# A change to a kernel

A Trainium2 kernel in raw Bass. Each change is traced through the code before it is run; then its result is given, and at the end why.

## The inputs

From the reference program:

~~~python
D_MODEL = 1024
BATCH = 1
SEQ = 512
DEPTH = 2
N_A_LAYERS = DEPTH // 2
N_B_LAYERS = DEPTH - N_A_LAYERS
EPS = 1e-6
CHUNK = 128
A_WIDTH = 2 * D_MODEL
A_GROUP_WIDTH = 256
A_GROUPS = A_WIDTH // A_GROUP_WIDTH
HEAD_DIM = 128
DILATED_GROUPS = ((128, 1), (512, 4), (2048, 16))
N_GROUPS = len(DILATED_GROUPS)
Q_HEADS_PER_GROUP = D_MODEL // HEAD_DIM
KV_HEADS_PER_GROUP = 2
Q_PER_KV = Q_HEADS_PER_GROUP // KV_HEADS_PER_GROUP
N_Q_HEADS = N_GROUPS * Q_HEADS_PER_GROUP
N_KV_HEADS = N_GROUPS * KV_HEADS_PER_GROUP
B_WIDTH = Q_HEADS_PER_GROUP * HEAD_DIM
BAND = 128
DEPTH_2 = 1
HEAD_DIM_2 = 64
FOX_HEADS = 8
DIFF_HEADS = 4
FOX_WIDTH = FOX_HEADS * HEAD_DIM_2
DIFF_WIDTH = DIFF_HEADS * 2 * HEAD_DIM_2
MIX_WIDTH = FOX_WIDTH + DIFF_WIDTH
IN_WIDTH = 3 * FOX_WIDTH + FOX_HEADS + 3 * DIFF_WIDTH
D_FF = ((8 * D_MODEL // 3 + 255) // 256) * 256
BLOCK_Q = 128
_drawn_inputs = setup_inputs
def setup_inputs(seed=0):
    out = dict(first_inputs(seed))
    for name, value in second_inputs(seed + 1).items():
        if name != "x":
            out[name + "_2"] = value
    return out
def setup_inputs(seed=0):
    import zlib
    import numpy as np
    out = dict(_drawn_inputs(seed))
    spreads = {}
    factors = {'a_ada_b': 8.0,
     'a_norm_g': 4.894,
     'a_sgu_g': 8.0,
     'a_b_spatial': 8.0,
     'kv_ada_b': 8.0,
     'kv_norm_g': 8.0,
     'k_norm_g': 8.0,
     'b_ada_b': 8.0,
     'b_norm_g': 8.0,
     'b_q_norm_g': 8.0,
     'ln1_g_2': 42.424,
     'ln2_g_2': 42.761,
     'b_f_2': 192.487,
     'fox_qk_g_2': 59.235,
     'diff_qk_g_2': 64.0,
     'diff_lam_2': 3.196,
     'diff_norm_g_2': 200.0}
    for name, (base, spread) in spreads.items():
        noise = np.random.default_rng([zlib.crc32(name.encode()), seed]).standard_normal(out[name].shape)
        drawn = base * np.exp(spread * noise) if base else spread * noise
        out[name] = __import__('jax').numpy.asarray(drawn.astype(out[name].dtype))
    for name, factor in factors.items():
        out[name] = (out[name] * factor).astype(out[name].dtype)
    return out
~~~

## The kernel

This version passes the check below. Parts that the changes do not touch are left out, as marked.

~~~python
import math
import numpy as np
import concourse.bass as bass
from concourse import mybir
from concourse.alu_op_type import AluOpType as ALU
F32 = mybir.dt.float32
F32R = mybir.dt.float32r
ACT = mybir.ActivationFunctionType
AX = mybir.AxisListType.X
P = 128
TOK = 512
TB = TOK // P
# ... lines 13 to 38 left out
ROWS = [("whole", w) for w in range(W_GU1 + FF_GROUPS[0][2])]
# ... lines 40 to 113 left out
def program(nc, d):
    base = 16512
    top = [base]
    def at(name, shape, off, dt=F32):
        return nc.alloc_sbuf_tensor_at(name, shape, dt, offset=off)
# ... lines 119 to 230 left out
    c_rows = [at(f"c_rows{kind}", [P, 4, TOK], big + (24 + 16 * kind) * KB) for kind in range(2)]
    c_row = [c_rows[n % 2][:, n // 2, :] for n in range(8)]
    c_masked = [at(f"c_masked{n}", [P, TOK], big + (32 + 16 * (n % 2) + 2 * (n // 2)) * KB) for n in range(8)]
    cum_dram = nc.dram_tensor("cum_rows", (8, TOK), F32, kind="Internal").ap()
# ... lines 235 to 315 left out
    fgate_act, fgate_dve, c_masked_done, dist_scaled = sem("fgate_act"), sem("fgate_dve"), sem("c_masked_done"), sem("dist_scaled")
    cum_stored, c_row_loaded = sem("cum_stored"), sem("c_row_loaded")
    qk2_done, s2_freed, max2_part, exp2_done = sem("qk2_done"), sem("s2_freed"), sem("max2_part"), sem("exp2_done")
    inv2_done, p2_ready, turn2_done, pt2_done, pv2_done = sem("inv2_done"), sem("p2_ready"), sem("turn2_done"), sem("pt2_done"), sem("pv2_done")
# ... lines 320 to 334 left out
    UNITS2 = [(kind, qb) for qb in range(TB) for kind in (2, 0, 1)]
# ... lines 336 to 366 left out
    def s_reads(u):
        before = sum(2 if kind == 2 else 1 for kind, qb in UNITS2[:u])
        return before, before % 2
    block = nc.Block()
    with block:
        @block.sync
        def _(sp):
# ... lines 374 to 476 left out
            def tail_load(n):
                used = FF_GROUPS[2][1] * 256 if n >= ROW_OF["whole", W_DOWN[2]] else 2048
                src = weights[bass.ds(n, 1), :, 0:used].rearrange("a p n -> p (a n)")
                kind, before = ROWS[n - 2]
                if kind == "whole":
# ... lines 482 to 537 left out
        def _(act):
# ... lines 539 to 809 left out
            def spread_load():
                act.wait_ge(cum_stored, 16)
                for kind in range(2):
                    rows = cum_dram.rearrange("(a k) t -> k a t", k=2)[kind]
                    act.dma_start(c_rows[kind][:, :, :], rows.partition_broadcast(P)).then_inc(c_row_loaded, 16)
# ... lines 815 to 823 left out
            for t in range(1, 5):
# ... lines 825 to 827 left out
                for u in range(12):
# ... lines 829 to 835 left out
                    kind, qb = UNITS2[u]
                    width = (qb + 1) * P
                    sets = 2 if kind == 2 else 1
# ... lines 839 to 992 left out
        def _(dve):
# ... lines 994 to 1410 left out
                    z_gate(2)
                    dve.wait_ge(acc_freed, 2 * W_OUTB - 16)
            head(0, 0, None, None, False, True)
            head(1, 1, 0, None, True, True)
            head(2, 0, 0, 0, True, True)
            with dve.Fori(2, QH // 2) as i:
                head(2 * i - 1, 1, i - 1, i - 2, True, True)
                head(2 * i, 0, i - 1, i - 1, True, True)
            head(QH - 1, 1, QH // 2 - 1, QH // 2 - 2, True, True)
            head(QH, 0, QH // 2 - 1, QH // 2 - 1, True, False)
            head_output(QH + 1, 1)
            head_rest(QH + 1, 1, QH // 2 - 1)
            gain(3, SCALE_1, G_LN1, 2)
            shift_split(1, SHIFT_1)
            nc.vector.memset(gate_one[:, :], 1.0).then_inc(fgate_dve, 1)
            for c in range(4):
                w = W_OUTB + c
                if c == 3:
                    dve.wait_ge(wfhi_done, 1)
                    nc.vector.tensor_tensor(wf_lo[:, :, 0:8], wf_raw[:, :, :], f32(wf_hi[:, :, 0:8]), ALU.subtract).then_inc(wflo_done, 1)
                for half in range(2):
                    update_x(2 * c + half, G[2 * (w % 2) + half][:, :], GATE_B, 2 * w + half + 1, 1, True)
                    if 0 < 2 * c + half < KT - 1:
                        x_rest(1, 2 * c + half - 1)
                if c < 3:
                    to_lo(*divmod(w + 2, 2))
            x_rest(1, KT - 2)
            u, par = divmod(W_Q2 + 1, 2)
            hi, lo = weights_at(u, par)
            dve.wait_ge(gate_hi_half, 1)
            ge(dve, lo_done, 2 * u + par - 2)
            nc.vector.tensor_tensor(lo[:, 0:1024], w_raw[par][:, 0:1024], f32(hi[:, 0:1024]), ALU.subtract)
            dve.wait_ge(hi_done, 2 * u + par - 1)
            nc.vector.tensor_tensor(lo[:, 1024:2048], w_raw[par][:, 1024:2048], f32(hi[:, 1024:2048]), ALU.subtract).then_inc(lo_done, 1)
            x_rest(1, KT - 1)
            x_norm(N_X2, 3, 1)
            h_split(3, SHIFT_1, False)
            shift_sum(1, 1)
            rescale(2, G[0][:, :], 2 * W_Q2 + 1)
            square_rest(31, sq_hi_2, sq[0], sq_lo_2)
            dve.wait_ge(fgate_act, 1)
            nc.vector.tensor_scalar(gate_min[:, :], T0[0:8, :], bf_col[:, :], 0.0, ALU.add, ALU.min).then_inc(fgate_dve, 1)
            dve.wait_ge(bias_ready, 2)
            dve.wait_ge(acc_freed, 2 * W_Q2 - 15)
            shifted(qk[0][0][:, :], pre[2][:, :], w_shift[:, 0:1], gains[:, 1:2], 3)
            to_lo(*divmod(W_Q2 + 2, 2))
            scale_first(norm2(0, 0), qk[0][0][:, :], qk[0][0][:, :], 1.0)
            newton(norm2(0, 0), 64)
            square_rest(32, sq_hi_2, sq[0], sq_lo_2)
            scale_last(norm2(0, 0), qk[0][0][:, :])
            dve.wait_ge(fgate_act, 3)
            dve.wait_ge(fgate_dve, 2)
            nc.vector.tensor_tensor(gate_log[:, :], gate_ln[:, :], gate_min[:, :], ALU.subtract).then_inc(fgate_dve, 1)
            dve.wait_ge(fgate_dve, 3)
            nc.vector.tensor_tensor_scan(cum[:, :], gate_one[:, :], gate_log[:, :], 0.0, ALU.mult, ALU.add).then_inc(fgate_dve, 1)
            def fox_rest(a):
                dve.wait_ge(mhi_done, 2 * a + 1)
                nc.vector.tensor_tensor(m_lo[:, a, :], AD[:, :], f32(m_hi[:, a, :]), ALU.subtract).then_inc(mlo_done, 1)
            def diff_first(a):
                scale_first(norm_d(a), d_out[:, :], T1[:, :], gains[:, 5:6]).then_inc(diff_freed, 1)
            def diff_last(a):
                newton(norm_d(a), P)
                scale_last(norm_d(a), d_out[:, :])
            def rest2(k):
                square_rest(k - N_2 + 31, sq_hi_2, sq[0], sq_lo_2)
            def diff_rest(a):
                dve.wait_ge(mhi_done, 2 * a + 2)
                nc.vector.tensor_tensor(m_lo[:, 4 + a, :], d_out[:, :], f32(m_hi[:, 4 + a, :]), ALU.subtract).then_inc(mlo_done, 1)
            def least(out, score, bias, start, value):
                return nc.vector.tensor_tensor_reduce(out, score, bias, -1.0, start, ALU.add, ALU.min, value)
            def mask_rows(a):
                mask = consts[:, K_MASK:K_MASK + P].unsqueeze(1).broadcast_to([P, TB, P])
                for kind in range(2):
                    nc.vector.tensor_tensor(c_masked[2 * a + kind][:, :].rearrange("p (b k) -> p b k", b=TB),
                                            c_row[2 * a + kind].rearrange("p (b k) -> p b k", b=TB), mask, ALU.add)\
                        .then_inc(c_masked_done, 1)
            def logits2(n):
                a, u = divmod(n, 12)
                kind, qb = UNITS2[u]
                width = (qb + 1) * P
                before, first = s_reads(u)
                sets = 2 if kind == 2 else 1
                dve.wait_ge(qk2_done, n + 1)
                if kind == 1 and n > 2:
                    dve.wait_ge(turn2_done, n - 2)
                if kind == 2:
                    dve.wait_ge(dist_scaled, a)
                    for e in range(2):
                        least(s_2[n % 3][:, e, 0:width], G[2 + (first + e) % 2][:, 0:width], consts[:, K_DIST + TOK - width:K_DIST + TOK],
                              FAR, stat2[:, 0, n % 2, e:e + 1]).then_inc(s2_freed, 1)
                else:
                    s, score, head = s_2[n % 3][:, 0, :], G[2 + first], 2 * a + kind
                    below, own = slice(0, width - P), slice(width - P, width)
                    start = FAR
                    if qb > 0:
                        start = stat2[:, 0, n % 2, 1:2]
                        least(s[:, below], score[:, below], c_row[head][:, below], FAR, start).then_inc(max2_part, 1)
                    dve.wait_ge(c_masked_done, head + 1)
                    if qb > 0:
                        dve.wait_ge(max2_part, 6 * a + sum(1 for k, b in UNITS2[:u + 1] if k < 2 and b > 0))
                    least(s[:, own], score[:, own], c_masked[head][:, own], start, stat2[:, 0, n % 2, 0:1]).then_inc(s2_freed, 1)
            def weights2(n):
                a, u = divmod(n, 12)
                kind, qb = UNITS2[u]
                width = (qb + 1) * P
                sets = 2 if kind == 2 else 1
                dve.wait_ge(exp2_done, n + 1)
                i0 = 20 * a + u + sum(2 for e in UNITS2[:u] if e[0] == 2)
                nc.vector.reciprocal(stat2[:, 2, n % 2, 0:sets], stat2[:, 1, n % 2, 0:sets]).then_inc(inv2_done, 1)
                dve.wait_ge(inv2_done, i0 + 1)
                p1 = s_2[n % 3][:, 0, 0:width]
                if kind < 2:
                    nc.vector.tensor_scalar(p1, p1, stat2[:, 2, n % 2, 0:1], None, ALU.mult).then_inc(p2_ready, 1)
                else:
                    nc.vector.tensor_scalar(p1, p1, stat2[:, 2, n % 2, 0:1], None, ALU.mult).then_inc(inv2_done, 1)
                    nc.vector.tensor_tensor(lam_inv[:, 0:1], stat2[:, 2, n % 2, 1:2], neg_lam[:, :], ALU.mult).then_inc(inv2_done, 1)
                    dve.wait_ge(inv2_done, i0 + 3)
                    stt(p1, s_2[n % 3][:, 1, 0:width], lam_inv[:, 0:1], p1, ALU.mult, ALU.add).then_inc(p2_ready, 1)
            def head_normed(mi, bank):
                scale_first(norm2(0, mi), qk[0][mi][:, :], bank[:, :], gains[:, 1 + mi:2 + mi]).then_inc(acc_freed, 1)
                if mi == 2:
                    rest2(norm2(0, 3))
                newton(norm2(0, mi), 64)
                scale_last(norm2(0, mi), qk[0][mi][:, :])
            def v2_copy(t, half):
                dve.wait_ge(mm_done, 2 * (W_Q2 + 3 * t) + half + 5)
                nc.vector.tensor_copy(v_2[t % 2][:, 2 * half:2 * half + 2, :], G[half][:, :].rearrange("p (t n) -> p t n", t=2))\
                    .then_inc(acc_freed, 1)
            head_normed(1, G[1])
            rest2(norm2(0, 2))
            to_lo(*divmod(W_Q2 + 3, 2))
            head_normed(2, G[2])
            head_normed(3, G[3])
            for half in range(2):
                v2_copy(0, half)
            dve.wait_ge(c_row_loaded, 32)
            mask_rows(0)
            for t in range(1, 5):
                w0 = W_Q2 + 3 * t
                a = t - 1
                project = t < 4
                for u in range(13):
                    n = 12 * a + u
                    if not project and u == 1:
                        rest2(norm_d(a - 1))
                    if u < 12:
                        logits2(n)
                        if project and u in (4, 6, 8):
                            rest2(norm2(t, u // 2 - 1))
                        if n >= 1:
                            weights2(n - 1)
                    if project and a >= 1 and u == 0:
                        rest2(norm_d(a - 1))
                    if project and u == 2:
                        rest2(norm2(t, 0))
                    if project and u == 10:
                        dve.wait_ge(s2_freed, 16 * a + s_reads(10)[0])
                        nc.vector.tensor_scalar(consts[:, K_DIST:K_DIST + TOK], consts[:, K_DIST:K_DIST + TOK], SLOPES_D[t] / SLOPES_D[a], None,
                                                ALU.mult).then_inc(dist_scaled, 1)
                        mask_rows(t)
                    if project and u in (2, 12):
                        to_lo(*divmod(w0 + (1 if u == 2 else 3), 2))
                    if a >= 1 and u == (1 if project else 2):
                        diff_first(a - 1)
                    if a >= 1 and u == (1 if project else 5):
                        diff_last(a - 1)
                    if a >= 1 and project and u == 4:
# ... lines 1578 to 1759 left out
        def _(pe):
# ... lines 1761 to 2117 left out
            for kt in range(KT):
                h_ready(3, kt)
                gates = split(T0[:, :], lambda kt: (wf_hi[:, kt, :], wf_lo[:, kt, :], h_hi[:, kt, :], h_lo[:, kt, :]), KT, (kt,))
                last = columns(G[1][:, :], W_Q2 % 2, 1, KT, h_hi, h_lo_of, (kt,))
            gates.then_inc(fg_done, 1)
            last.then_inc(mm_done, 1)
            def scores2(n):
                a, u = divmod(n, 12)
                kind, qb = UNITS2[u]
                if kind == 1:
                    return
                before, first = s_reads(u)
                for e in range(2):
                    if 16 * a + before + e >= 2:
                        pe.wait_ge(s2_freed, 16 * a + before + e - 1)
                    half = slice(64 * e, 64 * e + 64)
                    score = mm(G[2 + e][:, 0:(qb + 1) * P], qk[a % 2][kind][half, P * qb:P * qb + P], qk[a % 2][kind + 1][half, 0:(qb + 1) * P],
                               True, True)
                    if kind == 0 or e == 1:
                        score.then_inc(qk2_done, 1)
            def turn2(n):
                pe.wait_ge(p2_ready, n + 1)
                ge(pe, pt2_done, n)
                for b in range(UNITS2[n % 12][1] + 1):
                    turned = nc.tensor.transpose(T0[:, P * b:P * b + P], s_2[n % 3][:, 0, P * b:P * b + P], ident)
                turned.then_inc(turn2_done, 1)
            def values2(n):
                a, u = divmod(n, 12)
                kind, qb = UNITS2[u]
                if kind == 0:
                    return
                pe.wait_ge(pt2_done, n + 1)
                if u == 2:
                    ge(pe, mlo_done, 2 * a - 1)
                if u == 0:
                    pe.wait_ge(acc_freed, 2 * (W_Q2 + 3 * a) - 10)
                    if a > 0:
                        pe.wait_ge(diff_freed, a)
                q = slice(P * qb, P * qb + P)
                for b in range(qb + 1):
                    s = slice(P * b, P * b + P)
                    if kind == 2:
                        last = mm(T1[:, q], v_2[a % 2][:, b, P:2 * P], pt_2[n % 3][:, s], b == 0, b == qb)
                    else:
                        for e in range(2):
                            half = slice(64 * e, 64 * e + 64)
                            last = mm(AD[half, q], v_2[a % 2][:, b, half], pt_2[(n - 1 + e) % 3][:, s], b == 0, b == qb)
                last.then_inc(pv2_done, 1 if kind == 2 else 2)
            def m_lo_of(kt):
                return m_lo[:, kt, :]
            for mi in (2, 3):
                pe.wait_ge(lo_done, W_Q2)
                for kt in range(KT):
                    last = columns(G[mi][:, :], (W_Q2 + 1) % 2, mi % 2, KT, h_hi, h_lo_of, (kt,))
                    if kt == 1:
                        head_squares(norm2(0, mi - 2), half_r)
                last.then_inc(mm_done, 1)
            pe.wait_ge(lo_done, W_Q2 + 1)
            for mi in (4, 5):
                pe.wait_ge(acc_freed, 2 * W_Q2 + mi - 19)
                for tb in range(2):
                    if (mi, tb) == (5, 0):
                        rows(G[1][:, 0:256], W_Q2 % 2, 2, 0, 256, range(4))
                        head_squares(norm2(0, 3), half_r)
                        last = rows(G[1][:, 0:256], W_Q2 % 2, 2, 0, 256, range(4, KT))
                    else:
                        last = rows(G[mi % 2][:, 256 * tb:256 * tb + 256], W_Q2 % 2, 2 * (mi - 4) + tb, 0, 256)
                    if (mi, tb) == (4, 0):
                        head_squares(norm2(0, 2), half_r)
                last.then_inc(mm_done, 1)
            for t in range(1, 5):
                w0 = W_Q2 + 3 * t
                a = t - 1
                project = t < 4
                for u in range(12):
                    n = 12 * a + u
                    if u == 0:
                        pe.wait_ge(acc_freed, 2 * w0 - 18)
                        pe.wait_ge(rstd_done, norm2(a, 3) + 1)
                    if 3 < n <= 36 and u % 3 == 0:
# ... lines 2198 to 2208 stand in the diff
                    if project:
                        mi, w = u // 2, w0 + u // 4
                        par = w % 2
                        if u % 4 == 0:
                            pe.wait_ge(lo_done, w - 1)
                        if u == 10 or (u % 2 == 0 and mi < 5):
                            pe.wait_ge(acc_freed, 2 * w0 + mi - 17)
                        for part in range(2):
                            if mi < 4:
                                kt0 = 4 * (u % 2) + 2 * part
                                last = columns(G[mi % 2][:, :], par, mi % 2, KT, h_hi, h_lo_of, (kt0, kt0 + 1))
                            else:
                                last = rows(G[mi % 2][:, 256 * (u % 2):256 * (u % 2) + 256], par, u - 8, 0, 256, range(4 * part, 4 * part + 4))
                        if u % 2 == 1:
                            last.then_inc(mm_done, 1)
                        if u in (2, 4, 6, 8):
                            head_squares(norm2(t, u // 2 - 1), half_r)
                    if t == 4:
                        half = u % 2
                        if u < 2:
                            pe.wait_ge(lo_done, W_OUT2 - 1)
                            pe.wait_ge(acc_freed, 2 * W_OUT2 + half - 17)
                        pe.wait_ge(mlo_done, (4, 4, 4, 4, 5, 6)[u // 2])
                        columns(G[half][:, :], W_OUT2 % 2, half, KT, m_hi, m_lo_of, ((0, 4, 1, 5, 2, 6)[u // 2],))
                    if a >= 1 and u == (0 if project else 1):
                        head_squares(norm_d(a - 1), ones_r)
            turn2(46)
            values2(45)
            turn2(47)
            def last_values():
                head_squares(norm_d(3), ones_r)
                values2(47)
            pe.wait_ge(s2_freed, 64)
            output(W_OUT2, m_hi, m_lo_of, mlo_done, (3, 7), (0, 1, 4, 5), last_values)
            def gu_lo_of(kt):
                return gu_lo[:, kt, :]
            raw_chunk(2, W_GU1, 2, xg_hi, xg_lo_of, 2 * W_GU1 - 19, 3, N_X3)
            chunk_ready(W_GU1 // 2, 1)
            for half in range(2):
                pe.wait_ge(acc_freed, 2 * W_GU1 + half - 17)
            for kt in range(KT):
                h_ready(4, kt)
                for half in range(2):
                    last = columns(G[2 + half][:, :], 1, half, KT, h_hi, h_lo_of, (kt,))
                    if kt == KT - 1:
                        last.then_inc(mm_done, 1)
            for f in range(2, FF_GROUPS[0][2]):
                w = W_GU1 + f
                chunk_ready(*divmod(w, 2))
                for half in range(2):
                    if f == 2:
                        pe.wait_ge(acc_freed, 2 * w + half - 19)
                    else:
                        pe.wait_ge(gu_done, f - 1)
                    columns(G[2 * (w % 2) + half][:, :], w % 2, half, KT, h_hi, h_lo_of).then_inc(mm_done, 1)
            def product(i, j, out, h, k, t, start, stop):
                pe.wait_ge(part_lo_done, PART_AT[i, j])
                wh, wl = [slot_of(tiles, j).rearrange("p (k n) -> p k n", k=4) for tiles in (fast_hi, fast_lo)]
                a_hi, a_lo = quarter(h[0], k, t), quarter(h[1], k, t)
                for n in range(4):
                    for m, (w_part, a_part) in enumerate(((wh, a_hi), (wh, a_lo), (wl, a_hi))):
                        last = nc.tensor.matmul(out, w_part[:, n, :], a_part[:, n, :], start=start and n + m == 0, stop=stop and n + m == 5,
                                                skip_group_check=not start)
                last.then_inc(product_done, 1)
            def x_bank(i):
                return X_BANK[i % 2][:, 0:256]
            def y_bank(i):
                return Y_BANK[i % 2][:, 0:256]
            def fast_1(i):
                ge(pe, silu_second, i - 1)
                product(i, B11, x_bank(i), (h_hi, h_lo), 0, 0, True, True)
            def fast_2(i):
                if i >= 2:
                    pe.wait_ge(gate_first_done, i - 1)
                product(i, B21, Z_BANK[i % 2][:, 0:256], (h_hi, h_lo), 1, 0, True, True)
            def fast_3(i):
                pe.wait_ge(half_5_out, i + 1)
                pe.wait_ge(form_lo_done, 4)
                product(i, B22, y_bank(i), (f_hi, f_lo), 1, 0, False, True)
            def fast_4(i):
# ... lines 2289 to 2409 left out
    arrays.update(weights=weights, ada=np.stack(ada[FIRST_MODS:]), ada_first=ada_first, vecs=np.concatenate(rows, axis=0).T, tiles=tiles, blocks=blocks,
                  x=src["x"][0].T.reshape(KT, P, TOK).transpose(1, 0, 2),
                  spatial=src["a_w_spatial"][0].transpose(2, 0, 1), forget=w_in_2[:, :, 1536:1544])
    return {f"in_{name}": np.ascontiguousarray(a) for name, a in arrays.items()}
def kernel(**inputs):
# ... lines 2415 to 2418 left out
    d = {n[3:]: nc.dram_tensor(n, a.shape, mybir.dt.from_np(a.dtype), kind="ExternalInput").ap() for n, a in arrays.items()}
    d["out"] = nc.dram_tensor("out", (P, KT, TOK), F32, kind="ExternalOutput").ap()
# ... lines 2421 to 2423 left out
~~~

## The check

Each version is built for the chip and then run in the instruction-level simulator with its race detector on. The run must end, and the outputs must be finite and agree with the reference within bounds. A version can fail by a data race, a semaphore race, a deadlock, NaN or inf, wrong values, a read of memory that it has not written, or a refusal by the build. The simulator fills memory that was never written with NaN and refuses most reads of bytes that still belong to an earlier tile.

## Change 1, to the kernel above

~~~diff
--- before.py
+++ after.py
@@ -2198,11 +2198,14 @@
                         values2(n - 4)
                     if project or u < 2:
                         scores2(n)
+                    if not project and u in (2, 5, 8):
+                        values2(n - 3)
+                        scores2(n + 1)
                     if n >= 2:
                         turn2(n - 2)
-                    if not project and u in (2, 5, 6, 8, 9):
+                    if not project and u in (6, 9):
                         scores2(n + 1)
-                    if n >= 3 and not (project and u % 3 == 2):
+                    if n >= 3 and u % 3 != 2 or u == 11 and not project:
                         values2(n - 3)
                     if not project and u == 3:
                         scores2(n + 1)
~~~

### Trace

1. The diff is one hunk in the PE unit loop.
   - At t=4, u in (2,5,8), `values2(n - 3)` and `scores2(n + 1)` now stand before `turn2(n - 2)`. They touch AD, G[2]/G[3], qk2_done, pv2_done and s2_freed.
   - The later `scores2(n + 1)` keeps only u 6 and 9.
   - The `values2(n - 3)` condition is rewritten.

2. Does the rewritten condition drop or double a values call? Python reads it as `(n >= 3 and u % 3 != 2) or (u == 11 and not project)`. For project steps this equals the old test. At t=4 (n=36..47), u=2, 5, 8 take values2(35), (38), (41) in the new block, and u=11 takes values2(44). Each is issued once, so pv2_done totals hold.

3. Are scores complete? At t=4: u=0 gives 36, u=1 gives 37, u=2 gives 39, u=3 gives 40, u=5 gives 42, u=6 gives 43, u=8 gives 45, u=9 gives 46. Kind 1 units return early. The set and its order are unchanged.

4. Can scores2(39) hang before turn2(36)? It has u=3, before=4, so its s2_freed waits are 48+4+0-1=51 and 52. logits2(38) gives 52. That is kind 1 and waits `turn2_done, n - 2` = 36, met by turn2(35), issued at u=1. For scores2(42), the last wait is 56, from logits2(41), which needs turn2_done 39, from turn2(38) at u=4. For scores2(45), logits2(44) needs 42, from turn2(41) at u=7. No cycle arises from these waits.

5. Does moving values2 add a wait? values2(35) needs pt2_done 36, from the evacuation of turn2(35), and the turn2(36) behind it has `ge(pe, pt2_done, n)` with the same 36. values2(38) adds `ge(pe, mlo_done, 5)` ahead of scores2(42). The DVE place of the fifth mlo_done increment is among left-out lines, so this stays undecided.

6. Which buffers does the inversion of scores and turn expose? logits2(39), kind 2, writes `s_2[n % 3][:, e, 0:width]`: slot 0, e=0 and 1, width 256. turn2(36) reads `s_2[n % 3][:, 0, P * b:P * b + P]`: slot 0, e=0, columns 0:128. They overlap, so the write must follow that read.

7. What orders them? logits2(39) waits `qk2_done, n + 1` = 40 and `dist_scaled` = 3. The explicit turn2_done wait is under `if kind == 1 and n > 2`, so kind 2 lacks it. Before the change, the u=2 step issued turn2(36) and then scores2(39), whose e=1 matmul raises qk2_done to 40. The Trainium skill's TensorE page says matmuls start and complete in program order, so 40 proved the transpose had finished. After the change, scores2(39) raises 40 before turn2(36) is issued, and the proof is gone.

8. Does another path close it? DVE runs logits2(38), weights2(37), then logits2(39). logits2(38) waits only for turn2_done 36, which is turn2(35). weights2(37) waits exp2_done 38, the exponent of unit 37, which needs logits2(37) rather than turn2(36). The ACT body is left out. The explicit kind 1 wait covers just turn2(n-3), which suggests that the exponent chain does not imply it. diff_first(2) falls at DVE u=2; its squares are issued at PE u=1, also before turn2(36). No printed line supplies the order.

9. Later trips: logits2(42) writes slot 0, read by turn2(39), now behind scores2(42) at u=5. logits2(45) writes slot 0, width 512, while turn2(42) reads 0:384 behind scores2(45) at u=8. Between them DVE has weights2(40) and weights2(43), neither waiting for those turns. For comparison, scores2(40) at u=3 follows turn2(37), and scores2(43) follows turn2(40); those kind 0 writes stay ordered.

10. PSUM: scores2 still waits s2_freed for its G bank, AD and T1 writes keep their order on PE, and T0 is still guarded by pt2_done. Nothing new arises there.

11. Weighing: the unordered pair in steps 6 to 9 occurs three times, first at turn2(36) against logits2(39). The unseen mlo_done placement in step 5 is a possible hang, at a later trip. The forecast is a data race on s_2, with DVE overwriting a slot that the PE transpose still reads.

Verdict before the run: it fails with a data race (chance of passing: 9 in 100).

### Result

The version failed with a data race.

~~~text
RaceCondition: Single-core race (core 0)
WRITE(s_20_200) without proper synchronization with prior op READ(s_20_200) which is PE instruction #4828, but this WRITE is only synchronized with PE instructions through #4827.
Prior Instruction I-11055 :  PE Matmult wait:S[pt2_done]>=36 out=[dt.float32@turn0_set:[[512, 128], [1, 128]]] in=[dt.float32@consts_71_set:[[920, 128], [1, 128]], dt.float32@s_20_200_set:[[1024, 128], [1, 128]]] start_tensor_calc=True stop_tensor_calc=True is_transpose=True tile_size=(128, 128) tile_position=(0, 0)  update:S[turn2_done]++1
Current Instruction I-5708 : DVE TENSOR_TENSOR_REDUCE_ADD_MIN wait:S[dist_scaled]>=3 out=[dt.float32@s_20_200_set:[[1024, 128], [1, 256]], dt.float32@stat2_57_set+2:[[12, 128], [1, 1]]] in=[dt.float32@acc2_set:[[512, 128], [1, 256]], dt.float32@consts_71_set+512:[[920, 128], [1, 256]], 1000000000000000000000000000000, -1] isa_opcode=174 verify=True op_name=TENSOR_TENSOR_REDUCE_ADD_MIN rd1_en=True subdim=0 shape=CustomDveShape.TTSS imm2=0.0 row=1 perf_max=0 stateful=False 
~~~

## Trying a fix

Steps 6 and 7 found it: turn2(36), waiting pt2_done 36, is PE #4828's read; logits2(39), waiting dist_scaled 3, is the write, covered only through #4827. Extending the kind 1 turn2_done wait to kind 2 also covers units 42 and 45 while keeping the early scores.

~~~diff
--- before.py
+++ after.py
@@ -1492,5 +1492,5 @@
                 sets = 2 if kind == 2 else 1
                 dve.wait_ge(qk2_done, n + 1)
-                if kind == 1 and n > 2:
+                if kind > 0 and n > 2:
                     dve.wait_ge(turn2_done, n - 2)
                 if kind == 2:
~~~

Units 39, 42 and 45 now wait for turn2_done 37, 40 and 43 before writing slot 0. Those turns need p2_ready 37, 40 and 43, which DVE raises earlier, so no printed wait closes a cycle. Kind 0 writes still follow their turns through qk2_done. The remaining risk is values2(38), whose mlo_done 5 now stands ahead of scores2(42); the line that raises it is left out. Chance of passing: 77 in 100.

The patched version passed the check.

The run confirms the order for units 39, 42 and 45, and that `values2(38)` ahead of `scores2(42)` does not hang in the simulator, the risk that the forecast left open. Only the three units together were tested, and the patched version was not run on a chip. The patch cures the fault and keeps the whole change. In project steps the new kind 2 wait is already implied by `qk2_done`. No other printed place needs mending.

## Why change 1 failed

A writer on another engine may reuse a slot only where a wait, direct or through a chain of waits, orders its write after the last read. The Trainium skill's TensorE page says matmuls complete in program order, so while the transpose stood before the unit's last score matmul, that matmul's `qk2_done` increment covered the read. The skill's overview calls engines independent unless a semaphore orders them, so on a chip raw logits could replace weights being transposed. That is not run.

The trace in hindsight. The forecast was right. Steps 6 and 7 decided it and hold, and the message confirms the first pair.

Step 5 left the earlier `mlo_done` wait of `values2(38)` open because its DVE side is left out. The patched version alters only the DVE condition and passes, so in the simulator this wait does not hang. Step 8 rested partly on the left-out ACT body and on an inference from the kind 1 wait; the message settles it for `turn2(36)`. The later pairs in step 9, `turn2(39)` with `logits2(42)` and `turn2(42)` with `logits2(45)`, follow from the same code, but no message names them.

To carry over. When a matmul whose semaphore admits a later writer is moved ahead of a PE read of the same rotating slot, check whether that semaphore was the only proof that the read had ended, for each kind of unit whose explicit wait is conditional.
